# A change to a kernel

A Trainium2 kernel in raw Bass for eight cores. Each change is traced through the code before it is run; then its result is given, and at the end why.

## The inputs

From the reference program:

~~~python
D_MODEL = 1024
BATCH = 16
SEQ = 4096
DEPTH = 1
PLE_DIM = 256
MIX_WIDTH = D_MODEL
CONV_WIDTH = MIX_WIDTH // 2
GROUP_DIM = 64
N_CONV_GROUPS = CONV_WIDTH // GROUP_DIM
CONV_K = 3
ATTN_WIDTH = MIX_WIDTH - CONV_WIDTH
HEAD_DIM = GROUP_DIM
N_ATTN_HEADS = ATTN_WIDTH // HEAD_DIM
D_FF = -(-8 * D_MODEL // (3 * 256)) * 256
Q_BLOCK = 128
EPS = 1e-6
IN_COLS = 3 * CONV_WIDTH + 3 * ATTN_WIDTH + N_ATTN_HEADS
kernel_name = "hybrid_conv_forgetting_attn_ple_layer"
def setup_inputs(seed: int = 0) -> dict:
    key = jax.random.key(seed)
    ks = jax.random.split(key, 20)
    f32 = jnp.float32
    nrm = lambda k, shape, fan_in: jax.random.normal(k, shape, f32) * (fan_in ** -0.5)
    gain = lambda k, shape: 1.0 + 0.05 * jax.random.normal(k, shape, f32)
    x = jax.random.normal(ks[0], (BATCH, SEQ, D_MODEL), f32)
    p = jax.random.normal(ks[1], (DEPTH, BATCH, SEQ, PLE_DIM), f32)
    mix_norm = gain(ks[2], (DEPTH, D_MODEL))
    w_in = nrm(ks[3], (DEPTH, D_MODEL, IN_COLS), D_MODEL)
    b_f = (jnp.linspace(1.0, 6.0, N_ATTN_HEADS, dtype=f32)[None, :]
           + 0.01 * jax.random.normal(ks[4], (DEPTH, N_ATTN_HEADS), f32))
    conv_w = nrm(ks[5], (DEPTH, CONV_K, CONV_WIDTH), CONV_K)
    mix_out_norm = gain(ks[6], (DEPTH, MIX_WIDTH))
    w_o = nrm(ks[7], (DEPTH, MIX_WIDTH, D_MODEL), MIX_WIDTH)
    ffn_norm = gain(ks[8], (DEPTH, D_MODEL))
    w_gate_up = nrm(ks[9], (DEPTH, D_MODEL, 2 * D_FF), D_MODEL)
    w_down = nrm(ks[10], (DEPTH, D_FF, D_MODEL), D_FF)
    ple_norm = gain(ks[11], (DEPTH, D_MODEL))
    w_ple_gate = nrm(ks[12], (DEPTH, D_MODEL, D_MODEL), D_MODEL)
    b_ple_gate = 0.01 * jax.random.normal(ks[13], (DEPTH, D_MODEL), f32)
    w_ple_proj = nrm(ks[14], (DEPTH, PLE_DIM, D_MODEL), PLE_DIM)
    final_norm = gain(ks[15], (D_MODEL,))
    return {"x": x, "p": p, "mix_norm": mix_norm, "w_in": w_in, "b_f": b_f,
            "conv_w": conv_w, "mix_out_norm": mix_out_norm, "w_o": w_o,
            "ffn_norm": ffn_norm, "w_gate_up": w_gate_up, "w_down": w_down,
            "ple_norm": ple_norm, "w_ple_gate": w_ple_gate, "b_ple_gate": b_ple_gate,
            "w_ple_proj": w_ple_proj, "final_norm": final_norm}
~~~

## The kernel

This version passes the check below. Parts that the changes do not touch are left out, as marked.

~~~python
import numpy as np
from contextlib import ExitStack
import concourse.bass as bass
import concourse.mybir as mybir
from concourse.bass_utils import run_bass_kernel_spmd
F32 = mybir.dt.float32
BF16 = mybir.dt.bfloat16
I32 = mybir.dt.int32
AF = mybir.ActivationFunctionType
ALU = mybir.AluOpType
D = 1024
S = 4096
T = 512
DFF = 2816
EPS = 1e-6
# ... lines 16 to 22 stand in the diff
class Buf:
    __slots__ = ("w", "r")
    def __init__(self):
        self.w = None
        self.r = {}
class Prog:
    ENG = ("pe", "act", "dve", "pool", "sp")
    def __init__(self):
        self.q = {e: [] for e in self.ENG}
        self.cnt = {e: 0 for e in self.ENG}
        self.dma_cnt = {}
        self.fin = {}
# ... lines 35 to 54 left out
    def op(self, eng, fn, reads=(), writes=()):
        deps = self._deps(reads, writes)
        self.cnt[eng] += 1
        tok = (eng, self.cnt[eng])
        self.q[eng].append((fn, deps, None))
        self._update(tok, reads, writes)
        return tok
    def dma(self, eng, fn, sem, reads=(), writes=()):
        deps = self._deps(reads, writes)
        self.dma_cnt[sem] = self.dma_cnt.get(sem, 0) + 16
        tok = (sem, self.dma_cnt[sem])
        self.q[eng].append((fn, deps, sem))
        self._update(tok, reads, writes)
        return tok
    def emit(self, nc, es):
        sems = {}
        for e in self.ENG:
            sems[e] = es.enter_context(nc.semaphore("s_" + e))
# ... lines 73 to 76 left out
        for engname in self.ENG:
            waited = {}
            for fn, deps, dsem in self.q[engname]:
# ... lines 80 to 88 left out
        def run(engname, eng, final=False):
            waited = {}
            idx = 0
            for fn, deps, dsem in self.q[engname]:
                for (k, v) in deps:
                    if waited.get(k, 0) < v:
                        eng.wait_ge(sems[k], rank[k][v] if k in rank else v)
                        waited[k] = v
                ins = fn(eng)
                if dsem is None:
                    idx += 1
                    if idx in needed[engname]:
                        ins.then_inc(sems[engname], 1)
                else:
                    ins.then_inc(sems[dsem], 16)
            if final:
                for name, v in self.dma_cnt.items():
                    if waited.get(name, 0) < v:
                        eng.wait_ge(sems[name], v)
# ... lines 108 to 115 left out
            run("dve", e)
        @block.gpsimd
        def _(e):
            run("pool", e)
        @block.sync
# ... lines 121 to 129 stand in the diff
class Sched:
    LAT = 0.15
    def __init__(self, P, Bps):
        self.P, self.Bps = P, Bps
        self.streams = []
        self.n = 0
        self.t = {e: 0.0 for e in Prog.ENG}
        self.dq = {"sp": 0.0, "pool": 0.0}
        self.busy = {e: 0.0 for e in Prog.ENG}
        self.free_banks = list(range(8))
        self.held = {"d": 0, "S": 0, "O": 0}
# ... lines 141 to 146 stand in the diff
        return key in self.ev
    def free(self, *banks):
        for b in banks:
            self.held[self.owner.pop(b)] -= 1
            self.free_banks.append(b)
    def spawn(self, gen, prio=1):
        st = Stream()
        st.gen, st.prio, st.num = gen, prio, self.n
        self.n += 1
        st.head = None
        self.streams.append(st)
        self._step(st, None)
# ... lines 159 to 163 left out
    def _ready(self, bufs_r, bufs_w):
        fin = self.P.fin
        t = 0.0
        for b in bufs_r:
            if b.w is not None:
                v = fin[b.w]
                if v > t:
                    t = v
        for b in bufs_w:
            if b.w is not None:
                v = fin[b.w]
                if v > t:
                    t = v
            for tok in b.r.items():
                v = fin[tok]
                if v > t:
                    t = v
        return t
    def _emit(self, st):
# ... lines 183 to 198 stand in the diff
            fn = r.fn
        if r.sem is None:
            tok = self.P.op(r.eng, fn, reads=r.reads, writes=writes)
            self.t[r.eng] = start + r.cost
            self.P.fin[tok] = start + r.cost + self.LAT
            self.busy[r.eng] += r.cost
        else:
            tok = self.P.dma(r.eng, fn, r.sem, reads=r.reads, writes=writes)
# ... lines 207 to 213 stand in the diff
            moved = True
            while moved:
                moved = False
                for st in list(self.streams):
                    while st.head is not None and not isinstance(st.head, Req) and st.head():
                        self._step(st, None)
                        moved = True
            self.streams = [st for st in self.streams if st.head is not None]
            if not self.streams:
                return
            best = {}
            for st in self.streams:
                r = st.head
# ... lines 227 to 239 stand in the diff
                prio = -1 if pen < 0 else st.prio
                best.setdefault(r.eng, []).append((start, prio, st.num, st))
            assert best, ("deadlock", [(st.gen.__name__, isinstance(st.head, Req)) for st in self.streams], self.held)
            pick = None
            for e, lst in best.items():
                m = min(lst, key=lambda c: c[0])
# ... lines 246 to 249 left out
            self._emit(pick[1][3])
def weight_specs():
    specs = []
    names = {}
    def add(name, **kw):
# ... lines 255 to 273 stand in the diff
                add(f"dn{ci}{dh}{i // 4}", kind="rows", w="w_dn", r0=(f_lo + i) * 128, rows=min(4, f_n - i),
# ... lines 275 to 281 stand in the diff
    return specs, names
def pack_weights(ws):
    specs, _ = weight_specs()
    out = np.zeros((len(specs), 128, 2048), np.float32)
    for i, g in enumerate(specs):
        if g["kind"] == "cols":
            w = np.concatenate([ws[g["w"]][:, c0:c0 + g["wd"]] for c0 in g["cs"]], axis=1)
        else:
            w = ws[g["w"]][g["r0"]:g["r0"] + g["rows"] * 128, g["c0"]:g["c0"] + g["ncol"]]
# ... lines 291 to 297 stand in the diff
    def dram(name, shape, kind="ExternalInput", dt=F32):
        return nc.dram_tensor(name, list(shape), dt, kind=kind).ap()
    x_d = dram("x", [SEQ_PER_CORE, S, D])
    pT_d = dram("pTd", [SEQ_PER_CORE, 256, S])
    specs, wname = weight_specs()
    NG = len(specs)
# ... lines 304 to 307 left out
    gconv_d = dram("gconv", [128, 4])
    gattn_d = dram("gattn", [128, 4])
    cw_d = dram("cw", [128, 12])
    bfbc_d = dram("bfbc", [128, 32])
    gfin_d = dram("gfin", [128, D])
    cst_d = dram("cst", [128, D])
    ident_d = dram("ident", [128, 128])
    tri_d = dram("tri", [128, 128])
    ones_d = dram("ones", [128, 128])
    maskb_d = dram("maskb", [128, 128])
    bdiag_d = dram("bdiag", [128, 128])
    bdeps_d = dram("bdeps", [128, 128])
    brow_d = dram("brow", [128, 128])
    y_d = dram("y", [SEQ_PER_CORE, S, D], kind="ExternalOutput")
    def sb(name, shape, dt):
        return es.enter_context(nc.sbuf_tensor(name, list(shape), dt))
    identb = sb("identb", [128, 128], BF16)
    trif = sb("trif", [128, 128], F32)
    onesf = sb("onesf", [128, 128], F32)
    onesb = sb("onesb", [128, 64], BF16)
    maskb = sb("maskb_s", [128, 128], BF16)
    bdiag = sb("bdiag_s", [128, 128], BF16)
    bdeps = sb("bdeps_s", [128, 128], BF16)
    brow = sb("brow_s", [128, 128], BF16)
    cst = sb("cst_s", [128, D], BF16)
    wf = sb("wf_s", [128, 8, 8], BF16)
    gpc = sb("gpc_s", [128, 24], F32)
    gconv = sb("gconv_s", [128, 4], F32)
    gattn = sb("gattn_s", [128, 4], F32)
# ... lines 337 to 343 stand in the diff
    nq = nseq * nblk
    NCY = nq + 1
    def xrow(k, tt):
        sq, blk = divmod(k, nblk)
        r0 = blk * T + tt * 128
        return sq, r0
    def cdma(eng, out, in_):
        P.dma(eng, lambda e, out=out, in_=in_: e.dma_start(out=out, in_=in_), "c_" + eng)
        P.fin[("c_" + eng, P.dma_cnt["c_" + eng])] = 12.0
    PS = [es.enter_context(nc.psum_tensor(f"ps{i}", [128, 512], F32)) for i in range(8)]
    Bps = [Buf() for _ in range(8)]
    Z = Sched(P, Bps)
    Z.cap["act"] = False
    pre = {}
    for tt in range(4):
        i = ftile.pop(0)
        sq, r0 = xrow(0, tt)
        tok = P.dma("sp", lambda e, o=xt[i][:], i_=x_d[sq, r0:r0 + 128, :]: e.dma_start(out=o, in_=i_), f"x{i}",
                    writes=[Bxt[i]])
# ... lines 363 to 390 stand in the diff
    cKb = sb("cKb", [128, 32, 8], F32)
    c72 = sb("c72", [128, 4, 72], BF16)
    lc = sb("lc", [128, 4, 8], F32)
    carry = sb("carry", [128, 8], F32)
    ccar = sb("ccar", [128, 4, 2], F32)
    BKT = [[Buf() for _ in range(8)] for _ in range(4)]
# ... lines 397 to 399 left out
    xnA = sb("xnA", [128, 8, T], BF16)
    BxnA = [Buf() for _ in range(4)]
    xnC = sb("xnC", [128, 8, T], BF16)
    BxnC = [Buf() for _ in range(4)]
    NXB = 2
    xnbf = [sb(f"xnbf{i}", [128, D], BF16) for i in range(NXB)]
    Bxnbf = [Buf() for _ in range(NXB)]
    fxb = list(range(NXB))
    stat = sb("stat", [128, 32], F32)
    Bstat = [[Buf() for _ in range(4)] for _ in range(4)]
# ... lines 410 to 412 left out
    BQ = [Buf() for _ in range(4)]
    crow = sb("crow", [128, T], BF16)
    Bcrow = Buf()
# ... lines 416 to 423 left out
    GB = sb("GB", [128, T], F32)
    BGB = Buf()
    lsq = [sb(f"lsq{i}", [128, T], BF16) for i in range(4)]
    Blsq = [Buf() for _ in range(4)]
    cu = sb("cu", [128, T + 2], F32)
# ... lines 429 to 445 left out
    wslot = [sb(f"wslot{i}", [128, 2048], BF16) for i in range(NSLOT)]
    Bslot = [Buf() for _ in range(NSLOT)]
    def op0(eng, fn, writes):
        P.fin[P.op(eng, fn, writes=writes)] = Z.t[eng]
    op0("dve", lambda e: e.memset(crow[:], 0.0), [Bcrow])
    op0("dve", lambda e: e.memset(c72[:], 0.0), [Bc72])
    pwc = sb("pwc", [128, 2], F32)
# ... lines 453 to 458 stand in the diff
    for c in range(NCY):
        if c < nq:
            v = [] if early_v(c) else ["va", "vb"]
            seq += v + ["q0", "q1", "k0", "k1"]
        if c >= 1:
# ... lines 464 to 466 left out
        if c >= 1:
            for ci, (f_lo, f_n) in enumerate(FCH):
                seq += [f"gu{j}" for j in range(f_lo, f_lo + f_n)]
                for dh in range(2):
                    seq += [f"dn{ci}{dh}{i}" for i in range((f_n + 3) // 4)]
        if early_v(c + 1):
# ... lines 473 to 483 stand in the diff
    def wstream():
        seen = set()
        for i, name in enumerate(seq):
            g = wname[name]
            n = specs[g]["n"]
            s_ = i % NSLOT
            j = i - NSLOT
            if j >= 0:
                yield lambda: j in released and Z.has("wb", j)
            o = wslot[s_][:, 0:n]
# ... lines 494 to 513 stand in the diff
        for w in ws:
            released.add(w[2])
    def take(lst, bufs):
        j = min(lst, key=lambda i: Z._ready((), (bufs[i],)))
        lst.remove(j)
        return j
    hmap = {}
    def loader():
        order = [("n", 0), ("n", 1)] if nq > 1 else [("n", 0)]
# ... lines 523 to 526 left out
        for kind, k in order:
            for tt in range(4):
                if (kind, k) == ("n", 0):
                    i = pre[tt]
                else:
# ... lines 532 to 534 left out
                    yield Req("sp", lambda e, o=xt[i][:], i_=x_d[sq, r0:r0 + 128, :]: e.dma_start(out=o, in_=i_),
                              writes=[Bxt[i]], sem=f"x{i}", size=2.6)
                if kind == "n":
                    Z.spawn(norm1_tt(k, tt, i), 2)
                else:
                    hmap[k, tt] = i
                    Z.sig("h", k, tt)
    def ptload():
        for k in range(nq):
            if k > 0:
                yield lambda: Z.has("ple", k - 1)
            sq, blk = divmod(k, nblk)
# ... lines 547 to 602 stand in the diff
        sq, r0 = xrow(k, tt)
        yield Req("sp", lambda e: e.dma_start(out=y_d[sq, r0:r0 + 128, :], in_=h[:]), reads=[Bxt[i]], sem=f"y{i}",
                  size=3.5)
        ftile.append(i)
    hcnt = {}
    def h_add(k, tt, dh, b, stage, need, then):
        i = hmap[k, tt]
        hh = xt[i]
        yield Req("dve", lambda e: e.tensor_tensor(out=hh[:, dh * 512:(dh + 1) * 512],
                                                   in0=hh[:, dh * 512:(dh + 1) * 512], in1=PS[b][:], op=ALU.add),
                  reads=[Bps[b]], writes=[Bxt[i]], cost=0.69)
        Z.free(b)
        hcnt[k, tt, stage] = hcnt.get((k, tt, stage), 0) + 1
        if hcnt[k, tt, stage] == need:
# ... lines 617 to 626 stand in the diff
    def ln_done(c):
        lncnt[c] = lncnt.get(c, 0) + 1
    def ln_need(c):
        n = 0
        if c < nq:
# ... lines 632 to 686 left out
    def copy_out(eng, dst, Bdst, b, key, scale=None, wait=None):
        if wait:
            yield wait
        if eng == "act":
            yield Req("act", lambda e: e.activation(out=dst, in_=PS[b][:], func=AF.Copy, scale=scale or 1.0),
                      reads=[Bps[b]], writes=[Bdst], cost=0.6)
        else:
            yield Req("dve", lambda e: e.tensor_copy(out=dst, in_=PS[b][:]), reads=[Bps[b]], writes=[Bdst], cost=0.69)
# ... lines 695 to 700 stand in the diff
        Z.free(b)
        Z.spawn(fchain(k), 0)
    def attn_norm(k):
        for hp in range(4):
            yield lambda: win(k + 1) and Z.has("lsq", k, hp)
            yield Req("act", lambda e, hp=hp: e.activation(out=sqa[:], in_=Or[hp][:], func=AF.Square),
                      reads=[BOr[hp]], writes=[Bsqa], cost=0.6)
            def f(e, b, hp=hp):
                e.matmul(PS[b][:], lhsT=bdiag[:], rhs=sqa[:], start=True, stop=False)
                return e.matmul(PS[b][:], lhsT=bdeps[:], rhs=lsq[hp][:], start=False, stop=True)
# ... lines 711 to 719 left out
            yield Req("dve", lambda e, hp=hp: e.scalar_tensor_tensor(out=yTa[:, hp, :], in0=Or[hp][:],
                                                                     scalar=gattn[:, hp:hp + 1], in1=rs[:],
                                                                     op0=ALU.mult, op1=ALU.mult),
                      reads=[BOr[hp], Brs, Bconst], writes=[ByTa[hp]], cost=0.75)
            Z.sig("rsfree")
# ... lines 725 to 730 stand in the diff
            yield lambda: ("c", n) in cmm
            b = cmm["c", n]
            if c == 0 and k % nblk == 0:
                yield Req("dve", lambda e: e.memset(ccar[:], 0.0), writes=Bccar, cost=0.1)
            yield Req("act", lambda e, b=b: e.activation(out=cu[:, 2:T + 2], in_=PS[b][:], func=AF.Copy),
# ... lines 736 to 787 left out
    cyc = {"c": 0, "done": 0.0, "tot": 1.0}
    units = []
    first_unit = {}
    for k in range(nq):
        blk = k % nblk
        first_unit[k] = len(units)
        for hp in range(4):
            for kt in range(4 * blk):
                units.append((k, hp, kt, 0, False))
            for j in range(4):
                units.append((k, hp, 4 * blk + j, 128 * j, True))
# ... lines 799 to 810 stand in the diff
                               and (k == 0 or Z.has("attn", k - 1)))
                Z.cap["act"] = True
            kb = kt // 4
            def fqk(e, b0, b1, hp=hp, kt=kt, c0=c0, dg=dg):
                ins = None
                for s_, b in ((0, b0), (1, b1)):
                    r = slice(64 * s_, 64 * s_ + 64)
                    ins = e.matmul(PS[b][:, c0:T], lhsT=KT[r, hp, kt * 128:(kt + 1) * 128], rhs=Q2[r, hp, c0:T],
                                   start=True, stop=not dg)
                if dg:
                    for s_, b in ((0, b0), (1, b1)):
                        r = slice(64 * s_, 64 * s_ + 64)
# ... lines 823 to 839 stand in the diff
                b = sbank[u][s_]
                pi = 2 * (u % NPU) + s_
                h = 2 * hp + s_
                bias = lc[:, kt % 4, h:h + 1] if dg else cKb[:, kt, h:h + 1]
                yield Req("act", lambda e, b=b, pi=pi, c0=c0, bias=bias: e.activation(
                    out=Pb[pi][:, c0:T], in_=PS[b][:, c0:T], func=AF.Exp, bias=bias, scale=1.0),
                    reads=[Bps[b], Blc if dg else BcKb], writes=[BP[pi]], cost=0.24 + 0.427 * (T - c0) / 512)
                Z.free(b)
            del sbank[u]
            acnt["exp"] = u + 1
# ... lines 850 to 855 stand in the diff
            blk = k % nblk
            if not dg:
                Z.spawn(gbc(k, hp), 1)
                ob = lb = None
                for kp in range(2 * blk):
                    yield lambda: acnt["exp"] > u + 1
                    ob_, lb_ = ob, lb
                    def fpv(e, *bb, u=u, kt=2 * kp, hp=hp, ob_=ob_, lb_=lb_, fi=(kp == 0), la=(kp == 2 * blk - 1)):
                        o_, l_ = bb if bb else (ob_, lb_)
                        ins = None
# ... lines 866 to 871 left out
                        for s_ in range(2):
                            for d in range(2):
                                q_ = 64 * s_ + 32 * d
                                ins = e.matmul(PS[l_][q_:q_ + 32, :], lhsT=onesb[:, 0:32],
                                               rhs=Pb[2 * ((u + d) % NPU) + s_][:], start=fi, stop=la,
                                               tile_position=(0, q_))
                        return ins
# ... lines 879 to 889 stand in the diff
            ob = lb = None
            for j in range(4):
                yield lambda: acnt["exp"] > u
                c0 = 128 * j
                ob_, lb_ = ob, lb
                def fpd(e, *bb, u=u, kt=4 * blk + j, hp=hp, c0=c0, ob_=ob_, lb_=lb_, j=j):
                    o_, l_ = bb if bb else (ob_, lb_)
                    ins = None
                    for b, v in ((o_, True), (l_, False)):
                        for s_ in range(2):
                            h = 2 * hp + s_
                            ins = e.matmul(PS[b][64 * s_:64 * s_ + 64, c0:T],
                                           lhsT=VA[:, kt, h * 64:(h + 1) * 64] if v else onesb[:],
# ... lines 903 to 913 stand in the diff
            if hp == 3:
                Z.sig("attn", k)
# ... lines 916 to 925 stand in the diff
    Z.sig("gbfree")
    def off_out(k, hp, ob, lb):
        yield lambda: Z.has("GB", k, hp) and (k == 0 or Z.has("yTa", k - 1, hp))
        yield Req("dve", lambda e: e.tensor_tensor(out=Or[hp][:], in0=GB[:], in1=PS[ob][:], op=ALU.mult),
                  reads=[BGB, Bps[ob]], writes=[BOr[hp]], cost=0.69)
# ... lines 931 to 960 left out
        def f(e, b, lo=0):
            ins = None
            for kc in range(lo, lo + 4):
                ins = e.matmul(PS[b][:], lhsT=wv[:, kc, cols:cols + 128], rhs=xsrc[:, kc, :], start=(kc == 0),
                               stop=(kc == 7))
            return ins
# ... lines 967 to 973 left out
    def emit_v(k):
# ... lines 975 to 979 left out
        for tt in range(4):
            src = lambda cc, t: xnA[:, cc, t * 128:(t + 1) * 128]
            b = yield from tokmm(src, [BxnA[tt]], tt, (wa, wb))
            Z.spawn(copy_out("dve", VA[:, blk * 4 + tt, :], BVA[blk], b, ("V", k, tt)), 0)
        wrel((wa, wb))
        def ff(e, b):
            ins = None
            for tt in range(4):
                for kc in range(8):
# ... lines 989 to 995 stand in the diff
        ti = take(fth, Bth)
        t_, Bt = th[ti], Bth[ti]
        yield Req("act", lambda e: e.activation(out=t_[:], in_=PS[bg][:], func=AF.Tanh, scale=0.5), reads=[Bps[bg]],
                  writes=[Bt], cost=0.6)
# ... lines 1000 to 1035 left out
    def tokmm(src, Bsrc, tt, ws, bias_dh=None):
        va = [w[0][:, 0:2048].rearrange("p (a b) -> p a b", a=4) for w in ws]
        def f(e, b, lo=0):
            ins = None
            for c in range(lo, lo + 4):
                ins = e.matmul(PS[b][:], lhsT=src(c, tt), rhs=va[c // 4][:, c % 4, :], start=(c == 0),
                               stop=(c == 7 and bias_dh is None))
            if lo and bias_dh is not None:
# ... lines 1044 to 1052 stand in the diff
    def dense():
        for c in range(NCY):
            front, back = c < nq, c >= 1
            k = c - 1
            cyc["c"] = c
# ... lines 1058 to 1060 left out
            if front:
# ... lines 1062 to 1064 left out
                for nm in "qk":
                    for i in range(2):
                        (w,) = yield from W(f"{nm}{i}")
                        for h in range(2):
                            hp = 2 * i + h
                            b = yield from mm_fm(128 * h, xnA, BxnA, w)
                            if nm == "q":
                                wt = (lambda hp=hp: Z.has("QK", c - 1, hp)) if c > 0 else None
                                Z.spawn(copy_out("act", Q2[:, hp, :], BQ[hp], b, ("Q", c, hp), scale=0.125, wait=wt), 0)
# ... lines 1074 to 1115 left out
            if back:
                yield lambda: all(Z.has("n2", k, t) for t in range(4))
                for ci, (f_lo, f_n) in enumerate(FCH):
# ... lines 1119 to 1131 left out
                    for dh in range(2):
# ... lines 1133 to 1135 left out
                        for tt in range(4):
                            def fd(e, b, lo, hi, tt=tt, va=va, f_n=f_n):
                                ins = None
                                for j in range(lo, hi):
                                    ins = e.matmul(PS[b][:], lhsT=actT[:, j, tt * 128:(tt + 1) * 128],
# ... lines 1141 to 1143 left out
                            for gi in range(ng):
                                lo, hi = 4 * gi, min(4 * gi + 4, f_n)
                                yield lambda: all(len(x) > 1 for x in boxes[lo:hi])
                                rd = BactT[lo:hi] + [ws[gi][1]]
                                if gi == 0:
                                    (b,) = yield Req("pe", lambda e, b, fd=fd, lo=lo, hi=hi: fd(e, b, lo, hi), reads=rd,
                                                     nb=1, cost=(hi - lo) * MM)
                                else:
# ... lines 1152 to 1158 stand in the diff
                yield from emit_v(c + 1)
            if back:
                yield lambda: Z.has("pT", k)
                wp = None
                for dh in range(2):
                    ws = yield from W(f"pg{dh}a", f"pg{dh}b")
# ... lines 1165 to 1167 left out
                    for tt in range(4):
# ... lines 1169 to 1173 left out
                        def fpp(e, b, tt=tt, dh=dh, ppv=ppv):
                            ins = None
                            for pc in range(2):
                                ins = e.matmul(PS[b][:], lhsT=pT[:, pc, tt * 128:(tt + 1) * 128],
                                               rhs=ppv[:, pc, dh * 512:(dh + 1) * 512], start=(pc == 0), stop=(pc == 1))
                            return ins
                        (bu,) = yield Req("pe", fpp, reads=[BpT, wp[1], Bconst], nb=1, cost=2 * MM)
                        box.append(bu)
                        adv(3 * MM)
                    wrel(ws)
                wrel([wp])
# ... lines 1185 to 1190 stand in the diff
    Z.spawn(attn_qk(), 3)
    Z.spawn(attn_exp(), 3)
    Z.spawn(attn_pv(), 2)
    Z.run()
    P.emit(nc, es)
    P.sbuf_left = nc.sbuf_bytes_remaining
    P.sched = Z
# ... lines 1198 to 1217 left out
    ws = {"w_in": f(w_in[0]), "w_o": f(w_o[0]), "w_gu": f(w_gate_up[0]), "w_dn": f(w_down[0]),
          "w_pg": f(w_ple_gate[0]), "w_pp": f(w_ple_proj[0])}
# ... lines 1220 to 1227 left out
    shared["bfbc"] = f(np.tile(np.broadcast_to(np.asarray(b_f[0])[None, :], (128, 8)), (1, 4)))
    shared["gfin"] = f(np.broadcast_to(np.asarray(final_norm)[None, :], (128, D)))
    cs = np.zeros((128, D), np.float32)
# ... lines 1231 to 1236 left out
    key = _nblk
    if key not in _NC_CACHE:
# ... lines 1239 to 1253 left out
~~~

## The check

Each version is built for the chip and then run in the instruction-level simulator with its race detector on. The run must end, and the outputs must be finite and agree with the reference within bounds. A version can fail by a data race, a semaphore race, a deadlock, NaN or inf, wrong values, a read of memory that it has not written, or a refusal by the build. The simulator fills memory that was never written with NaN and refuses most reads of bytes that still belong to an earlier tile.

## Change 1, to the kernel above

~~~diff
--- before.py
+++ after.py
@@ -16,7 +16,7 @@
 NCORES = 8
 SEQ_PER_CORE = 2
 NEG = -30000.0
-FCH = ((0, 11), (11, 11))
+FCH = ((0, 8), (8, 8), (16, 6))
 NSLOT = 6
 NTILE = 6
 NPU = 4
@@ -121,9 +121,15 @@
         def _(e):
             run("sp", e, final=True)
 class Req:
-    __slots__ = ("eng", "fn", "reads", "writes", "cost", "nb", "grp", "sem", "size", "pen")
-    def __init__(self, eng, fn, reads=(), writes=(), cost=0.2, nb=0, grp="d", sem=None, size=0, pen=None):
-        self.eng, self.fn, self.reads, self.writes = eng, fn, list(reads), list(writes)
+    __slots__ = ("eng", "fn", "reads", "writes", "cost", "nb", "grp", "sem", "size", "pen",
+                 "nb2", "mode")
+    def __init__(self, eng, fn, reads=(), writes=(), cost=0.2, nb=0, grp="d", sem=None, size=0, pen=None,
+                 nb2=0, mode=("F", "F")):
+        self.eng, self.fn, self.writes = eng, fn, list(writes)
+        self.reads = []
+        for b in reads:
+            self.reads.extend(b if isinstance(b, tuple) else (b,))
+        self.nb2, self.mode = nb2, mode
         self.cost, self.nb, self.grp, self.sem, self.size, self.pen = cost, nb, grp, sem, size, pen
 class Stream:
     __slots__ = ("gen", "prio", "head", "num")
@@ -141,6 +147,7 @@
         self.owner = {}
         self.cap = {"d": 8, "S": 4, "O": 2}
         self.ev = set()
+        self.mode = "F"
     def sig(self, *key):
         self.ev.add(key)
     def has(self, *key):
@@ -183,16 +190,20 @@
         r = st.head
         banks = None
         writes = r.writes
-        if r.nb:
+        if r.nb + r.nb2:
             order = sorted(self.free_banks, key=lambda b: self._ready((), (self.Bps[b],)))
-            banks = order[:r.nb]
-            for b in banks:
+            banks = order[:r.nb + r.nb2]
+            for i, b in enumerate(banks):
                 self.free_banks.remove(b)
-                self.owner[b] = r.grp
-                self.held[r.grp] += 1
+                self.owner[b] = r.grp if i < r.nb else "O"
+                self.held[self.owner[b]] += 1
             writes = writes + [self.Bps[b] for b in banks]
         start = max(self.t[r.eng], self._ready(r.reads, writes))
-        if r.nb:
+        if r.eng == "pe":
+            if self.mode != r.mode[0]:
+                start += 0.09
+            self.mode = r.mode[1]
+        if r.nb + r.nb2:
             fn0 = r.fn
             fn = lambda e, fn0=fn0, banks=banks: fn0(e, *banks)
         else:
@@ -207,7 +218,7 @@
             self.t[r.eng] = start + 0.1
             q = max(start, self.dq[r.eng]) + r.size
             self.dq[r.eng] = q
-            self.P.fin[tok] = q + 2.0
+            self.P.fin[tok] = q + (1.5 if r.eng == "sp" else 7.0)
         self._step(st, banks)
     def run(self):
         while True:
@@ -227,13 +238,17 @@
                 if not isinstance(r, Req):
                     continue
                 ready = self._ready(r.reads, r.writes)
-                if r.nb:
-                    if len(self.free_banks) < r.nb or self.held[r.grp] + r.nb > self.cap[r.grp]:
+                nb = r.nb + r.nb2
+                if nb:
+                    if len(self.free_banks) < nb or self.held[r.grp] + r.nb > self.cap[r.grp]:
                         continue
-                    if r.grp == "d" and self.held["d"] + r.nb > 8 - self.cap["O"] - self.cap["S"]:
-                        if self.cap["act"]:
+                    if r.nb2 and self.held["O"] + r.nb2 > self.cap["O"]:
+                        continue
+                    if r.grp == "d" and self.cap["act"]:
+                        keep = self.cap["S"]
+                        if self.held["d"] + r.nb > 8 - self.cap["O"] - keep:
                             continue
-                    tb = sorted(self._ready((), (self.Bps[b],)) for b in self.free_banks)[r.nb - 1]
+                    tb = sorted(self._ready((), (self.Bps[b],)) for b in self.free_banks)[nb - 1]
                     ready = max(ready, tb)
                 pen = r.pen() if r.pen is not None else 0.0
                 start = max(self.t[r.eng], ready) + max(pen, 0.0)
@@ -255,19 +270,19 @@
         names[name] = len(specs)
         specs.append(kw)
     for i, h in enumerate("ab"):
-        add("v" + h, kind="rows", w="w_in", r0=512 * i, rows=4, c0=2560, ncol=512)
+        add("v" + h, gain=0, kind="rows", w="w_in", r0=512 * i, rows=4, c0=2560, ncol=512)
     for i in range(2):
-        add(f"q{i}", kind="cols", w="w_in", cs=(1536 + 256 * i,), wd=256)
-        add(f"k{i}", kind="cols", w="w_in", cs=(2048 + 256 * i,), wd=256)
+        add(f"q{i}", gain=0, kind="cols", w="w_in", cs=(1536 + 256 * i,), wd=256)
+        add(f"k{i}", gain=0, kind="cols", w="w_in", cs=(2048 + 256 * i,), wd=256)
     for dh in range(2):
         for i, h in enumerate("ab"):
             add(f"wo{dh}{h}", kind="rows", w="w_o", r0=512 * i, rows=4, c0=512 * dh, ncol=512)
     for c in range(4):
-        add(f"cu{c}", kind="cols", w="w_in", cs=(512 + 128 * c, 1024 + 128 * c), wd=128)
+        add(f"cu{c}", gain=0, kind="cols", w="w_in", cs=(512 + 128 * c, 1024 + 128 * c), wd=128)
     for i in range(2):
-        add(f"cb{i}", kind="cols", w="w_in", cs=(256 * i,), wd=256)
+        add(f"cb{i}", gain=0, kind="cols", w="w_in", cs=(256 * i,), wd=256)
     for j in range(DFF // 128):
-        add(f"gu{j}", kind="cols", w="w_gu", cs=(128 * j, DFF + 128 * j), wd=128)
+        add(f"gu{j}", gain=8, kind="cols", w="w_gu", cs=(128 * j, DFF + 128 * j), wd=128)
     for ci, (f_lo, f_n) in enumerate(FCH):
         for dh in range(2):
             for i in range(0, f_n, 4):
@@ -275,7 +290,7 @@
                     c0=512 * dh, ncol=512)
     for dh in range(2):
         for i, h in enumerate("ab"):
-            add(f"pg{dh}{h}", kind="rows", w="w_pg", r0=512 * i, rows=4, c0=512 * dh, ncol=512)
+            add(f"pg{dh}{h}", gain=16, kind="rows", w="w_pg", r0=512 * i, rows=4, c0=512 * dh, ncol=512)
     add("pp", kind="rows", w="w_pp", r0=0, rows=2, c0=0, ncol=1024)
     for g in specs:
         g["n"] = g["rows"] * g["ncol"] if g["kind"] == "rows" else 8 * g["wd"] * len(g["cs"])
@@ -291,7 +306,8 @@
         nr = w.shape[0] // 128
         out[i, :, 0:g["n"]] = w.reshape(nr, 128, w.shape[1]).transpose(1, 0, 2).reshape(128, -1)
     return out
-MM = 0.2135
+MM = 0.216
+RATE, AHEAD, PAIR, PAIR2, LATE, PVW = 1.0, 1.5, 1.5, 1.0, 6.0, 0.0
 def build(nc, nblk=8, nseq=SEQ_PER_CORE):
     P = Prog()
     es = ExitStack()
@@ -337,7 +353,6 @@
     cw = sb("cw_s", [128, 12], F32)
     bfbc = sb("bfbc_s", [128, 32], F32)
     gfin = sb("gfin_s", [128, D], F32)
-    Bconst = Buf()
     xt = [sb(f"xt{i}", [128, D], F32) for i in range(NTILE)]
     Bxt = [Buf() for _ in range(NTILE)]
     ftile = list(range(NTILE))
@@ -363,28 +378,24 @@
         P.fin[tok] = 8.0
         pre[tt] = i
     cdma("sp", gpc[:], gpc_d[:, :])
-    cdma("sp", trif[:], tri_d[:, :])
-    cdma("sp", onesf[:], ones_d[:, :])
-    cdma("sp", gconv[:], gconv_d[:, :])
-    cdma("sp", gattn[:], gattn_d[:, :])
-    cdma("sp", cw[:], cw_d[:, :])
-    cdma("sp", bfbc[:], bfbc_d[:, :])
-    cdma("sp", gfin[:], gfin_d[:, :])
     cdma("pool", identb[:], ident_d[:, :])
     cdma("pool", wf[:], wf_d[:, :].rearrange("p (a b) -> p a b", a=8))
-    cdma("pool", onesb[:], ones_d[:, 0:64])
-    cdma("pool", maskb[:], maskb_d[:, :])
-    cdma("pool", bdiag[:], bdiag_d[:, :])
-    cdma("pool", bdeps[:], bdeps_d[:, :])
-    cdma("pool", brow[:], brow_d[:, :])
-    cdma("pool", cst[:], cst_d[:, :])
-    Bc_sp, Bc_pool = Buf(), Buf()
-    Bc_sp.w = ("c_sp", P.dma_cnt["c_sp"])
-    Bc_pool.w = ("c_pool", P.dma_cnt["c_pool"])
-    cdummy = sb("cdummy", [128, 4], F32)
-    Z.t["dve"] = 12.0
-    tok = P.op("dve", lambda e: e.memset(cdummy[:], 0.0), reads=[Bc_sp, Bc_pool], writes=[Bconst])
-    P.fin[tok] = 12.0
+    Be_sp, Be_pool = Buf(), Buf()
+    Be_sp.w = ("c_sp", P.dma_cnt["c_sp"])
+    Be_pool.w = ("c_pool", P.dma_cnt["c_pool"])
+    Bearly = (Be_sp, Be_pool)
+    Bl_sp, Bl_pool = Buf(), Buf()
+    Bconst = (Bl_sp, Bl_pool)
+    def consts():
+        for o, i_ in ((trif, tri_d), (onesf, ones_d), (bfbc, bfbc_d), (cw, cw_d), (gconv, gconv_d), (gattn, gattn_d),
+                      (gfin, gfin_d)):
+            yield Req("sp", lambda e, o=o, i_=i_: e.dma_start(out=o[:], in_=i_[:, :]), sem="l_sp", size=0.3)
+        for o, i_ in ((cst[:], cst_d[:, :]), (maskb[:], maskb_d[:, :]), (onesb[:], ones_d[:, 0:64]),
+                      (bdiag[:], bdiag_d[:, :]), (bdeps[:], bdeps_d[:, :]), (brow[:], brow_d[:, :])):
+            yield Req("pool", lambda e, o=o, i_=i_: e.dma_start(out=o, in_=i_), sem="l_pool", size=0.3)
+        Bl_sp.w = ("l_sp", P.dma_cnt["l_sp"])
+        Bl_pool.w = ("l_pool", P.dma_cnt["l_pool"])
+        Z.sig("const")
     KT = sb("KT", [128, 4, S], BF16)
     VA = sb("VA", [128, 32, 512], BF16)
     cK = sb("cK", [128, 32, 8], F32)
@@ -453,6 +464,10 @@
     Bpwc = Buf()
     op0("pool", lambda e: e.memset(pwc[:, 0:1], EPS), [Bpwc])
     op0("pool", lambda e: e.memset(pwc[:, 1:2], -0.5), [Bpwc])
+    Bwf = Buf()
+    tok = P.op("dve", lambda e: e.tensor_tensor(out=wf[:], in0=wf[:], in1=gpc[:, 0:8].unsqueeze(2).to_broadcast([128, 8, 8]),
+                                                op=ALU.mult), reads=[Be_sp, Be_pool], writes=[Bwf])
+    P.fin[tok] = 8.0
     def early_v(k):
         return 0 < k < nq and k % nblk != 0
     seq = []
@@ -473,11 +488,25 @@
             seq += ["va", "vb"]
         if c >= 1:
             seq += ["pg0a", "pg0b", "pp", "pg1a", "pg1b"]
-    wst = {"issued": 0, "used": 0}
+    wst = {"used": 0}
+    wready = set()
     released = set()
     Bwst = [Buf() for _ in range(NG)]
-    def wback(g, s_, i):
-        n = specs[g]["n"]
+    def wfirst(g, s_, i):
+        sp = specs[g]
+        n = sp["n"]
+        if "gain" in sp:
+            k0, nk = (sp["r0"] // 128, sp["rows"]) if sp["kind"] == "rows" else (0, 8)
+            wd = n // nk
+            def sc(e):
+                ins = None
+                for kc in range(nk):
+                    o = wslot[s_][:, kc * wd:(kc + 1) * wd]
+                    j = sp["gain"] + k0 + kc
+                    ins = e.tensor_scalar(out=o, in0=o, scalar1=gpc[:, j:j + 1], scalar2=None, op0=ALU.mult)
+                return ins
+            yield Req("dve", sc, reads=[Bearly], writes=[Bslot[s_]], cost=1.2)
+        wready.add(i)
         yield Req("sp", lambda e: e.dma_start(out=wst_d[g, :, 0:n], in_=wslot[s_][:, 0:n]), reads=[Bslot[s_]],
                   writes=[Bwst[g]], sem=f"b{s_}", size=n * 256 / 200e3)
         Z.sig("wb", i)
@@ -494,20 +523,20 @@
             if g not in seen:
                 seen.add(g)
                 yield Req("pool", lambda e, o=o, g=g, n=n: e.dma_start(out=o, in_=wpack_d[g, :, 0:n]),
-                          writes=[Bslot[s_]], sem=f"c{s_}", size=n * 512 / 160e3)
-                Z.spawn(wback(g, s_, i), 1)
+                          writes=[Bslot[s_]], sem=f"c{s_}", size=n * 512 / 300e3)
+                Z.spawn(wfirst(g, s_, i), 1)
             else:
                 yield Req("sp", lambda e, o=o, g=g, n=n: e.dma_start(out=o, in_=wst_d[g, :, 0:n]),
                           reads=[Bwst[g]], writes=[Bslot[s_]], sem=f"w{s_}", size=n * 256 / 200e3)
+                wready.add(i)
                 Z.sig("wb", i)
-            wst["issued"] = i + 1
     def W(*names):
         out = []
         for name in names:
             i = wst["used"]
             assert seq[i] == name, (i, seq[i], name)
             wst["used"] += 1
-            yield lambda: wst["issued"] > i
+            yield lambda: i in wready
             out.append((wslot[i % NSLOT], Bslot[i % NSLOT], i))
         return out
     def wrel(ws):
@@ -547,56 +576,40 @@
             i_ = pT_d[sq].rearrange("(c p) s -> p c s", c=2)[:, :, blk * T:(blk + 1) * T]
             yield Req("pool", lambda e, i_=i_: e.dma_start(out=pT[:, :, :], in_=i_), writes=[BpT], sem="pT", size=3.0)
             Z.sig("pT", k)
-    def rstd(g, tt, src, Bsrc, junk, Bjunk):
+    jk = sb("jk", [128, D], BF16)
+    Bjk = Buf()
+    def rstd(g, tt, src, Bsrc):
+        junk = jk[:]
         ss = stat[:, g * 8 + tt:g * 8 + tt + 1]
         rr = stat[:, g * 8 + 4 + tt:g * 8 + 5 + tt]
         yield Req("act", lambda e: e.activation(out=junk, in_=src, func=AF.Square, scale=1.0 / 32.0, accum_out=ss),
-                  reads=[Bsrc], writes=[Bjunk, Bstat[g][tt]], cost=1.25)
+                  reads=[Bsrc], writes=[Bjk, Bstat[g][tt]], cost=1.25)
         yield Req("pool", lambda e: e.tensor_tensor(out=rr, in0=ss, in1=pwc[:, 0:1], op=ALU.add),
                   reads=[Bpwc], writes=[Bstat[g][tt]], cost=0.3)
         yield Req("pool", lambda e: e.tensor_tensor(out=rr, in0=rr, in1=pwc[:, 1:2], op=ALU.pow),
                   writes=[Bstat[g][tt]], cost=0.4)
         return rr
-    def norm_tt(g, tt, src, Bsrc, goff, dst, Bdst, key, after=None, gate=None, on_act=False):
+    def norm_tt(g, tt, src, Bsrc, dst, Bdst, key, after=None):
+        rr = yield from rstd(g, tt, src, Bsrc)
         yield lambda: len(fxb) > 0
         xi = take(fxb, Bxnbf)
         xb, Bx = xnbf[xi], Bxnbf[xi]
-        rr = yield from rstd(g, tt, src, Bsrc, xb[:], Bx)
-        if on_act:
-            yield Req("act", lambda e: e.activation(out=xb[:], in_=src, func=AF.Copy, scale=rr),
-                      reads=[Bsrc, Bstat[g][tt]], writes=[Bx], cost=1.15)
-        else:
-            yield Req("dve", lambda e: e.tensor_scalar(out=xb[:], in0=src, scalar1=rr, scalar2=None, op0=ALU.mult),
-                      reads=[Bsrc, Bstat[g][tt]], writes=[Bx], cost=0.75)
+        yield Req("dve", lambda e: e.tensor_scalar(out=xb[:], in0=src, scalar1=rr, scalar2=None, op0=ALU.mult),
+                  reads=[Bsrc, Bstat[g][tt]], writes=[Bx], cost=0.75)
         if after:
             after()
-        def tr(e, b):
-            pbv = PS[b][:].bitcast(BF16)
-            ins = None
-            for kc in range(8):
-                ins = e.transpose(out=pbv[:, kc * 128:(kc + 1) * 128], in_=xb[:, kc * 128:(kc + 1) * 128],
-                                  identity=identb[:])
-            return ins
-        (b,) = yield Req("pe", tr, reads=[Bx, Bconst], nb=1, cost=0.55)
+        yield Req("sp", lambda e: e.dma_start_transpose(out=dst[:, :, tt * 128:(tt + 1) * 128], in_=xb[:]),
+                  reads=[Bx], writes=[Bdst[tt]], sem=f"t{g}{tt}", size=1.2)
         fxb.append(xi)
-        gb = gpc[:, goff:goff + 8].unsqueeze(2).to_broadcast([128, 8, 128])
-        yield Req("dve", lambda e: e.tensor_tensor(out=dst[:, :, tt * 128:(tt + 1) * 128],
-                                                   in0=PS[b][:].bitcast(BF16).rearrange("p (k t) -> p k t", k=8),
-                                                   in1=gb, op=ALU.mult),
-                  reads=[Bps[b], Bconst], writes=[Bdst[tt]], cost=1.22)
-        Z.free(b)
         Z.sig(key[0], key[1], tt)
     def norm1_tt(k, tt, i):
         if k >= 1:
             yield lambda: Z.has("convmm", k - 1) and (k < 2 or all(Z.has("n2", k - 2, t) for t in range(4)))
-        yield from norm_tt(0, tt, xt[i][:], Bxt[i], 0, xnA, BxnA, ("n1", k), after=lambda: ftile.append(i))
+        yield from norm_tt(0, tt, xt[i][:], Bxt[i], xnA, BxnA, ("n1", k), after=lambda: ftile.append(i))
     def final_tt(k, tt):
         i = hmap[k, tt]
         h = xt[i]
-        yield lambda: len(fxb) > 0
-        xi = take(fxb, Bxnbf)
-        rr = yield from rstd(3, tt, h[:], Bxt[i], xnbf[xi][:], Bxnbf[xi])
-        fxb.append(xi)
+        rr = yield from rstd(3, tt, h[:], Bxt[i])
         yield Req("dve", lambda e: e.scalar_tensor_tensor(out=h[:], in0=h[:], scalar=rr, in1=gfin[:], op0=ALU.mult,
                                                           op1=ALU.mult),
                   reads=[Bstat[3][tt], Bconst], writes=[Bxt[i]], cost=1.28)
@@ -617,10 +630,10 @@
             Z.spawn(then(k, tt), 0)
     def norm2_tt(k, tt):
         i = hmap[k, tt]
-        yield from norm_tt(1, tt, xt[i][:], Bxt[i], 8, xnC, BxnC, ("n2", k))
+        yield from norm_tt(1, tt, xt[i][:], Bxt[i], xnC, BxnC, ("n2", k))
     def norm3_tt(k, tt):
         i = hmap[k, tt]
-        yield from norm_tt(2, tt, xt[i][:], Bxt[i], 16, xnC, BxnC, ("n3", k))
+        yield from norm_tt(2, tt, xt[i][:], Bxt[i], xnC, BxnC, ("n3", k))
     def win(c):
         return c < 2 or Z.has("tanh", c - 2)
     lncnt = {}
@@ -695,6 +708,7 @@
         Z.free(b)
         Z.sig(*key)
     def zread(b, k):
+        yield lambda: Z.has("const")
         yield lambda: k == 0 or Z.has("fc", k - 1)
         yield Req("dve", lambda e: e.tensor_tensor(out=fst[:, 0:32], in0=PS[b][:, 0:32], in1=bfbc[:], op=ALU.add),
                   reads=[Bps[b], Bconst], writes=[Bfst])
@@ -725,6 +739,7 @@
             Z.sig("yTa", k, hp)
     cmm = {}
     def conv_chain():
+        yield lambda: Z.has("const")
         for n in range(4 * nq):
             k, c = divmod(n, 4)
             ac, Ba = acc[n % 2], Bacc[n % 2]
@@ -799,12 +814,28 @@
     first_unit[nq] = len(units)
     acnt = {"qk": 0, "exp": 0, "pv": 0}
     sbank = {}
-    def att_pen(k, u):
+    def lead(k, u):
         if cyc["c"] > k:
+            return -9.0
+        fr = (u - first_unit[k]) / (first_unit[k + 1] - first_unit[k])
+        return (fr - RATE * cyc["done"] / cyc["tot"]) * (first_unit[k + 1] - first_unit[k])
+    def qk_pen(k, u):
+        if Z.mode != "F":
             return -1.0
-        fr = (u - first_unit[k]) / (first_unit[k + 1] - first_unit[k])
-        return -1.0 if fr < 1.05 * cyc["done"] / cyc["tot"] else 0.6
+        ld = lead(k, u)
+        if ld >= 0.0:
+            return AHEAD + (PAIR if Z.held["S"] else 0.0)
+        if Z.held["S"] and ld > -LATE:
+            return PAIR2
+        return -1.0
+    def pv_pen(k, u):
+        if Z.mode != "F":
+            return -1.0
+        if acnt["exp"] - u > NPU - 2 or lead(k, u) < -LATE:
+            return -1.0 if lead(k, u) < 0 else 0.0
+        return PVW
     def attn_qk():
+        yield lambda: Z.has("const")
         for u, (k, hp, kt, c0, dg) in enumerate(units):
             if u == first_unit[k]:
                 yield lambda: (Z.has("fc", k) and all(Z.has("Q", k, h) and Z.has("K", k, h) for h in range(4))
@@ -823,17 +854,21 @@
                         h = 2 * hp + s_
                         e.matmul(PS[b][:, c0:T], lhsT=cst[r, h * 128:(h + 1) * 128], rhs=crow[r, c0:T],
                                  start=False, stop=False)
-                    for b in (b0, b1):
-                        ins = e.matmul(PS[b][:, c0:c0 + 128], lhsT=identb[:], rhs=maskb[:], start=False, stop=True)
+                    for m in range(2):
+                        for s_, b in ((0, b0), (1, b1)):
+                            r = slice(64 * ((m + s_) % 2), 64 * ((m + s_) % 2) + 64)
+                            ins = e.matmul(PS[b][:, c0:c0 + 128], lhsT=identb[r, :], rhs=maskb[r, :],
+                                           start=False, stop=(m == 1))
                 return ins
             w = (T - c0) / 512
-            bb = yield Req("pe", fqk, reads=[BKT[hp][kb], BQ[hp], Bconst] + ([Bcrow] if dg else []), nb=2, grp="S",
-                           cost=0.26 * w + ((0.26 * w + 0.2) if dg else 0.0), pen=lambda k=k, u=u: att_pen(k, u))
+            bb = yield Req("pe", fqk, reads=[BKT[hp][kb], BQ[hp], Bconst] + ([Bcrow] if dg else []), nb=2, grp="S", mode=("A", "A"),
+                           cost=0.225 * w + 0.02 + ((0.225 * w + 0.12) if dg else 0.0), pen=lambda k=k, u=u: qk_pen(k, u))
             sbank[u] = bb
             acnt["qk"] = u + 1
             if u + 1 == first_unit[k + 1] or units[u + 1][1] != hp:
                 Z.sig("QK", k, hp)
     def attn_exp():
+        yield lambda: Z.has("const")
         for u, (k, hp, kt, c0, dg) in enumerate(units):
             yield lambda: acnt["qk"] > u and acnt["pv"] > u - NPU
             for s_ in range(2):
@@ -850,6 +885,7 @@
             if u + 1 == first_unit[k + 1]:
                 Z.sig("expdone", k)
     def attn_pv():
+        yield lambda: Z.has("const")
         u = 0
         while u < len(units):
             k, hp, kt, c0, dg = units[u]
@@ -879,11 +915,11 @@
                     pr = [BP[2 * ((u + d) % NPU) + s_] for d in range(2) for s_ in range(2)]
                     rd = pr + [BVA[(2 * kp) // 4], Bconst]
                     if kp == 0:
-                        ob, lb = yield Req("pe", fpv, reads=rd, nb=2, grp="O", cost=0.85,
-                                           pen=lambda k=k, u=u: min(att_pen(k, u), 0.0))
+                        ob, lb = yield Req("pe", fpv, reads=rd, nb=2, grp="O", cost=0.77, mode=("B", "C"),
+                                           pen=lambda k=k, u=u: pv_pen(k, u))
                     else:
-                        yield Req("pe", fpv, reads=rd, writes=[Bps[ob], Bps[lb]], cost=0.85,
-                                  pen=lambda k=k, u=u: min(att_pen(k, u), 0.0))
+                        yield Req("pe", fpv, reads=rd, writes=[Bps[ob], Bps[lb]], cost=0.77, mode=("B", "C"),
+                                  pen=lambda k=k, u=u: pv_pen(k, u))
                     u += 2
                     acnt["pv"] = u
                 Z.spawn(off_out(k, hp, ob, lb), 0)
@@ -903,11 +939,11 @@
                                            rhs=Pb[2 * (u % NPU) + s_][:, c0:T], start=(j == 0), stop=(j == 3))
                     return ins
                 rd = [BP[2 * (u % NPU)], BP[2 * (u % NPU) + 1], BVA[blk], Bconst]
-                cost = 0.1 + 0.45 * (T - c0) / 512
+                cost = 0.02 + 0.45 * (T - c0) / 512
                 if j == 0:
-                    ob, lb = yield Req("pe", fpd, reads=rd, nb=2, grp="O", cost=cost)
+                    ob, lb = yield Req("pe", fpd, reads=rd, nb=2, grp="O", cost=cost, mode=("B", "B"))
                 else:
-                    yield Req("pe", fpd, reads=rd, writes=[Bps[ob], Bps[lb]], cost=cost)
+                    yield Req("pe", fpd, reads=rd, writes=[Bps[ob], Bps[lb]], cost=cost, mode=("B", "B"))
                 u += 1
                 acnt["pv"] = u
             Z.spawn(diag_out(k, hp, ob, lb), 0)
@@ -916,10 +952,10 @@
     def gbc(k, hp):
         yield lambda: Z.has("gbfree") and Z.has("fc", k)
         Z.ev.discard(("gbfree",))
-        (b,) = yield Req("pe", lambda e, b: e.matmul(PS[b][:], lhsT=cst[0:64, 256 * hp + 64:256 * hp + 192],
-                                                     rhs=crow[0:64, :], start=True, stop=True),
+        (b,) = yield Req("pe", lambda e, b: e.matmul(PS[b][:], lhsT=cst[:, 256 * hp + 64:256 * hp + 192],
+                                                     rhs=crow[:], start=True, stop=True),
                          reads=[Bcrow, Bconst], nb=1, cost=0.3)
-        yield Req("act", lambda e: e.activation(out=GB[:], in_=PS[b][:], func=AF.Exp), reads=[Bps[b]], writes=[BGB],
+        yield Req("act", lambda e: e.activation(out=GB[:], in_=PS[b][:], func=AF.Exp, scale=0.5), reads=[Bps[b]], writes=[BGB],
                   cost=0.6)
         Z.free(b)
         Z.sig("GB", k, hp)
@@ -989,7 +1025,7 @@
                     ins = e.matmul(PS[b][:, tt * 8:tt * 8 + 8], lhsT=xnA[:, kc, tt * 128:(tt + 1) * 128],
                                    rhs=wf[:, kc, :], start=(kc == 0), stop=(kc == 7))
             return ins
-        (b,) = yield Req("pe", ff, reads=BxnA + [Bconst], nb=1, cost=1.8)
+        (b,) = yield Req("pe", ff, reads=BxnA + [Bwf], nb=1, cost=1.0)
         Z.spawn(zread(b, k), 0)
     def silu(k, j, bg, ubox):
         yield lambda: len(fth) > 0 and lncnt.get(k + 1, 0) >= ln_need(k + 1)
@@ -1044,9 +1080,9 @@
                 ins = e.matmul(PS[b][:], lhsT=brow[:, :], rhs=cst[:, bias_dh * 512:(bias_dh + 1) * 512],
                                start=False, stop=True)
             return ins
-        (b,) = yield Req("pe", f, reads=Bsrc + [ws[0][1], Bconst], nb=1, cost=4 * MM)
+        (b,) = yield Req("pe", f, reads=Bsrc + [ws[0][1]], nb=1, cost=4 * MM)
         adv(4 * MM)
-        yield Req("pe", lambda e: f(e, b, 4), reads=Bsrc + [ws[1][1], Bconst], writes=[Bps[b]],
+        yield Req("pe", lambda e: f(e, b, 4), reads=Bsrc + [ws[1][1]] + ([] if bias_dh is None else [Bconst]), writes=[Bps[b]],
                   cost=(4 if bias_dh is None else 5) * MM)
         adv(4 * MM)
         return b
@@ -1152,7 +1188,7 @@
                                     yield Req("pe", lambda e, b=b, fd=fd, lo=lo, hi=hi: fd(e, b, lo, hi), reads=rd,
                                               writes=[Bps[b]], cost=(hi - lo) * MM)
                                 adv((hi - lo) * MM)
-                            Z.spawn(h_add(k, tt, dh, b, "d", 4, norm3_tt), 0)
+                            Z.spawn(h_add(k, tt, dh, b, "d", 2 * len(FCH), norm3_tt), 0)
                         wrel(ws)
             Z.cap["S"] = 4
             if early_v(c + 1):
@@ -1185,6 +1221,7 @@
                 Z.sig("ple", k)
     Z.spawn(wstream(), 0)
     Z.spawn(loader(), 1)
+    Z.spawn(consts(), 1)
     Z.spawn(ptload(), 2)
     Z.spawn(dense(), 1)
     Z.spawn(conv_chain(), 2)
~~~

### Trace

1. The hunks, in order.
- `FCH` becomes three chunks, 8, 8, 6 (was 11, 11): `actT` slots, `dn` names, `h_add` count.
- `Req`: tuples in `reads` are flattened; `nb2` and `mode` are added.
- `Sched`: bank ownership with `nb2`, cost-model numbers.
- `weight_specs`: a `gain` offset on v, q, k, cu, cb, gu, pg.
- Constants: early `gpc`, `identb`, `wf` on `c_sp`/`c_pool`; the rest move to `consts()` on `l_sp`/`l_pool`; `Bconst` becomes a tuple; `cdummy` is removed.
- `wf` is scaled in place on DVE (`Bwf`).
- `wfirst` scales a weight slot in place, then writes back; `wready` replaces `issued`.
- `rstd` writes to the new `jk`; `norm_tt` uses `dma_start_transpose` on `t{g}{tt}`.
- `Z.has("const")` gates on five streams; new penalties.
- Mask matmul split into row halves; `gbc` contracts over 128 rows with `scale=0.5`.
- `ff` and `tokmm` read lists; `h_add` need; `consts` spawned.

2. Scheduler. No printed `Req` passes `nb2`, so bank counts are as before. `keep = cap["S"]` gives the old limit, 8 − 2 − 4 = 2 while `cap["S"]` is 4. The timing numbers change the order of issue, and through `_ready` also which free bank or buffer is taken.

3. `FCH`. The sum 8+8+6 = 22 = 2816/128. Groups per chunk are 2, 2, 2; `dn2?1` has `rows=min(4, 6-4)` = 2, with `lo, hi` = 4, 6. `h_add` runs 3 chunks × 2 `dh` = 6 times, and need is `2 * len(FCH)` = 6. At most 8 `actT` slots are used where 11 were. Two held weight slots are fewer than the earlier three of `NSLOT = 6`.

4. Gains. `va`: `k0` = 0, `nk` = 4, `wd` = 2048/4 = 512, columns j = 0..3; `vb`: j = 4..7. `q0`: n = 8·256, `wd` = 256, j = 0..7. `gu`: `wd` = 256, j = 8..15. `pg?b`: j = 16+4+3 = 23 at most, inside `gpc` [128, 24]. The packed layout is partition p, row block kc, which matches `gpc[:, j]` as the removed `gb` used it. The scaled slot is written to `wst_d` after `sc` through `Bslot`, so reloads are scaled once only. `wready.add(i)` follows the emitted `sc`, so PE readers see the DVE token.

5. `gpc` and `wf` loads. `Be_sp.w` = (`c_sp`, 16), `Be_pool.w` = (`c_pool`, 32), both full counts. The `wf` multiply and every `sc` read them. `ff` reads `Bwf`. These accesses are ordered.

6. Late constants. `Bl_sp.w` = (`l_sp`, 112) and `Bl_pool.w` = (`l_pool`, 96) are set after the last load, and they are full totals. A reader emitted earlier would find `w = None`. `zread`, `conv_chain` and the three attention streams are gated; `fchain` is spawned from `zread`. `attn_norm`, `final_tt`, `fpp` and the biased `tokmm` come after attention of block 0 has begun. `gbc` comes from `attn_pv`. `mm_fm`'s read list is left out (lines 967 to 973).

7. Who orders the `identb` load before its first read? `cdma("pool", identb[:], ...)` increments `c_pool`. Earlier, the `cdummy` memset joined `c_pool` into `Bconst`. Now `fqk` reads `[BKT, BQ, Bconst, Bcrow]`, none holding `c_pool` directly. The DVE `wf` multiply waits for `c_pool` ≥ 32; PE's `ff` waits on that DVE token through `Bwf`; `fqk` needs `Z.has("fc", k)`, which follows `ff` via `zread`, so it is queued on PE behind that wait. The chain closes it, also for `fchain`.

8. `jk`. Every `rstd` writes it under `Bjk`, ACT after ACT, tracked as a write. It adds 2 KiB and is never read.

9. DMA transpose. Source `xb` is bf16 [128, 1024], destination SBUF, queue SP. The Trainium skill, "DMA: Bandwidth & Descriptors", requires HWDGE, a 2-byte type, an SBUF destination, partitions a multiple of 16 and 32-byte alignment; the offset `tt*128*2` = 256·tt bytes fits. It warns of two transposing streams; all of these come from SP, one stream. `fxb.append(xi)` follows the emitted DMA, whose token sits in `Bx.r`, so the next `tensor_scalar` into `xb` waits for it. On `t0{tt}`, trip k=1 writes `BxnA[tt]`, whose last writer is (`t0{tt}`, 16), so only one transfer is in flight per semaphore. `xnC` alternates `t1`/`t2` under `BxnC[tt]`. How the builder maps 1024 source columns onto [128, 8, 128] is not printed; the Trainium skill does not say.

10. `gbc`. K grows to 128 and the exponent is halved, which is right if rows 64..127 repeat rows 0..63. `fqk` already uses `cst[r, h*128...]` and `crow[r]` on both halves, and `crow` is zeroed at the start. The filling of `cs` (lines 1231 to 1236) is left out, so this is not settled by printed lines.

11. Mask matmuls, arithmetic. `identb[0:64,:]ᵀ·maskb[0:64,:]` adds mask rows 0..63 and zeros elsewhere; rows 64..127 add the rest. Each bank gets both halves, and `stop` falls on m = 1. The sum is right.

12. Mask matmuls, banks. Is one bank written from two row tiles with nothing between? First unit, (k=0, hp=0, kt=0, c0=0, dg=True), PE order:
- QK: rows 0:64 → b0, rows 64:128 → b1.
- `cst`/`crow`: rows 0:64 → b0, rows 64:128 → b1.
- m=0: s_=0 rows 0:64 → b0; s_=1 rows 64:128 → b1.
- m=1: s_=0 has (1+0)%2 = 1, rows 64:128 → b0; s_=1 has (1+1)%2 = 0, rows 0:64 → b1.

`lhsT=identb[r, :]` has 128 columns, so each write covers all four quadrants, columns c0:c0+128. Bank b0 is written from rows 0:64 and two instructions later from rows 64:128, same quadrants and columns; b1 the reverse. All eight matmuls are inside one `fn`, and `run` places waits only before `fn(eng)` and an increment only on the last instruction. The earlier code kept each 64-row tile on its own bank and added the mask with a full 128-row matmul.

13. Does program order protect it? The Trainium skill, "TensorE: Matmul & The Clock Gate", says matmuls start and end in order, yet those in different row groups run concurrently, a few ns apart. So the write to b0 at m=1 is not held until the write at m=0 has ended. The Trainium skill, "PSUM — Partial Sum Buffer", says different row tiles cannot access one bank at once, that software must synchronise them, and that such writes into one bank × quadrant raised the collision error. No semaphore separates them. This recurs on every diagonal unit: j = 1 at columns 128:256, the last at 384:512.

14. Weighing. The bank conflict of steps 12 and 13 does not depend on the schedule and is met at the first attention unit of block 0. A refusal or a wrong layout of the transpose, or an error in `gbc`, rests on unprinted lines; a refusal would come earlier, wrong values only at the end. The forecast is a PSUM bank conflict between two row tiles in `fqk`.

Verdict before the run: it fails with a data race (chance of passing: 22 in 100).

### Result

The version failed with a data race.

~~~text
PsumBankConflict: PSUM bank conflict (core 0): PE WRITE(ps0) and the earlier PE WRITE(ps0) both use PSUM bank 0, partitions 0-31, and nothing orders them: the earlier instruction is PE instruction #149 and engine PE is only synchronized with PE instructions through #136. PSUM collision: two Tensor Engine matmuls from different row tiles (stationary operands at SBUF partitions 0 and 64, tiling mode 64x128) write the same PSUM bank quadrant (partitions 0-127 and 0-127) without ordering. The PE array runs different row tiles of one tiling mode concurrently; on trn2 this is NRT error 1004 (PSUM_COLLISION) at 4 or more fp32 columns per matmul and silently wrong sums at 1-2 columns.
Prior Instruction I-224 :  PE Matmult out=[dt.float32@ps0_set:[[512, 128], [1, 128]]] in=[dt.bfloat16@maskb_s_set:[[128, 64], [1, 128]], dt.bfloat16@identb_set:[[128, 64], [1, 128]]] start_tensor_calc=False stop_tensor_calc=False tile_size=(64, 128) tile_position=(0, 0) 
Current Instruction I-226 :  PE Matmult out=[dt.float32@ps0_set:[[512, 128], [1, 128]]] in=[dt.bfloat16@maskb_s_set+8192:[[128, 64], [1, 128]], dt.bfloat16@identb_set+8192:[[128, 64], [1, 128]]] start_tensor_calc=False stop_tensor_calc=True tile_size=(64, 128) tile_position=(64, 0) 
Prior Instruction Traceback:
  File
~~~

## Trying a fix

Step 12 found it: PE instructions I-224 and I-226 are the m=0 and m=1 mask matmuls into ps0, from SBUF partitions 0 and 64. The repair must leave no bank with two row tiles; a full-height mask matmul does so, while one 64-row half cannot supply the mask.

~~~diff
--- before.py
+++ after.py
@@ -855,9 +855,6 @@
                         e.matmul(PS[b][:, c0:T], lhsT=cst[r, h * 128:(h + 1) * 128], rhs=crow[r, c0:T],
                                  start=False, stop=False)
-                    for m in range(2):
-                        for s_, b in ((0, b0), (1, b1)):
-                            r = slice(64 * ((m + s_) % 2), 64 * ((m + s_) % 2) + 64)
-                            ins = e.matmul(PS[b][:, c0:c0 + 128], lhsT=identb[r, :], rhs=maskb[r, :],
-                                           start=False, stop=(m == 1))
+                    for b in (b0, b1):
+                        ins = e.matmul(PS[b][:, c0:c0 + 128], lhsT=identb[:], rhs=maskb[:], start=False, stop=True)
                 return ins
             w = (T - c0) / 512
~~~

Within fqk each bank again meets one 64-row tile and then a full 128-row matmul, the form that passed before the change. The sum, the banks and the reads stay the same, and no space is added. The first run stopped in the first attention work, so a wrong transpose layout, unequal halves of cst or crow in gbc, or a later ordering fault could still show. A pass is more likely than not. Chance of passing: 77 in 100.

The patched version passed the check.

The run confirms that the restored 128-row mask matmul removes the conflict and that the forecast's other risks do not fail the check; the patched version was not run on a chip. The patch cures the fault and gives up only the row split of the mask. The try's "must leave no bank with two row tiles" is too strict: a semaphore wait that orders the two writes to a bank would also mend it. Apart from the fault, `mode=("A", "A")` in `fqk` is now inexact: a diagonal unit now ends in a full-height matmul, so the scheduler's `Z.mode` no longer describes it. That touches issue order, not results.

## Why change 1 failed

The rule that decides the case comes from the message and agrees with the page "PSUM — Partial Sum Buffer" that step 13 cites: different row tiles of one tiling mode may not write one bank and quadrant unless software orders them. Before the change, each 64-row tile of a unit kept to its own bank. A chip would be harmed: that page reports error 1004 at 4 or more fp32 columns, and these writes have 128 (not run).

The trace in hindsight. Steps 12 and 13 decided it, and they hold. The trace named no second fault, and none showed once the first was gone.

Steps 6, 7 (for `fchain`), 9 and 10 rested on left-out lines or on builder behaviour, and the lines that size and fill `actT`, on which step 3 leans, are not printed. The patched version keeps all of that code and passes, so in the simulator the build accepts `dma_start_transpose`, its layout into `xnA` and `xnC` gives values within the bounds, the 128-row `gbc` with `scale=0.5` agrees with the reference, and the late constants raise no race.

To carry over. When a full 128-row matmul is split into smaller row tiles, list for each PSUM bank which row tiles write it: two row tiles of one tiling mode writing the same bank and quadrant must be ordered, as by a semaphore between them, or be given separate banks.
